# A change to a kernel

A Trainium2 kernel in raw Bass. Each change is traced through the code before it is run; then its result is given, and at the end why.

## The inputs

From the reference program:

~~~python
D_MODEL = 1024
BATCH = 1
SEQ = 256
DEPTH = 1
CHUNK = 64
Q_BLOCK = 128
TOKEN_BLOCK = 128
EPS = 1e-6
SB_HEADS = 8
SB_HEAD_DIM = 64
SB_WIDTH = SB_HEADS * SB_HEAD_DIM
MLA_HEADS = 8
MLA_NOPE_DIM = 64
MLA_ROPE_DIM = 32
MLA_QK_DIM = MLA_NOPE_DIM + MLA_ROPE_DIM
MLA_V_DIM = 64
MLA_Q_RANK = 384
MLA_KV_RANK = 256
MLA_WIDTH = MLA_HEADS * MLA_V_DIM
ROPE_THETA = 10000.0
MIX_WIDTH = SB_WIDTH + MLA_WIDTH
IN_SPLITS = (SB_WIDTH, 2 * SB_WIDTH, 3 * SB_WIDTH,
             3 * SB_WIDTH + MLA_Q_RANK,
             3 * SB_WIDTH + MLA_Q_RANK + MLA_KV_RANK)
IN_PROJ_WIDTH = 3 * SB_WIDTH + MLA_Q_RANK + MLA_KV_RANK + MLA_ROPE_DIM
PEER_HEADS = 8
PEER_N_KEYS = 128
PEER_N_EXPERTS = PEER_N_KEYS * PEER_N_KEYS
PEER_KEY_DIM = 256
PEER_HALF_DIM = PEER_KEY_DIM // 2
PEER_TOPK = 16
DEPTH_2 = 2
GRID_W = 64
CTX_LEN = 256
FOURIER_WIDTH = D_MODEL // 4
FOURIER_GROUPS = 4
FOURIER_GROUP_DIM = FOURIER_WIDTH // FOURIER_GROUPS
DIFF_WIDTH = D_MODEL - FOURIER_WIDTH
def setup_inputs(seed=0):
    out = dict(first_inputs(seed))
    for name, value in second_inputs(seed + 1).items():
        if name != "x":
            out[name + "_2"] = value
    return out
def setup_inputs(seed=0):
    import zlib
    import numpy as np
    out = dict(_drawn_inputs(seed))
    spreads = {}
    factors = {'cq_norm': 5.559,
     'ckv_norm': 3.715,
     'q_norm': 4.879,
     'k_norm': 4.94,
     'sb_out_norm': 4.996,
     'mla_out_norm': 5.003,
     'ffn_norm': 8.0,
     'peer_w_q': 4.932,
     'peer_sub_keys': 4.917,
     'peer_u': 5.431,
     'peer_v': 4.919,
     'mix_norm_g_2': 2.792,
     'ev_lambda_q2_2': 8.0,
     'ev_lambda_k2_2': 8.0,
     'ev_subln_g_2': 25.98,
     'od_pw1_b_2': 43.292,
     'od_dw_b_2': 34.499,
     'od_ln_g_2': 91.336,
     'od_ln_b_2': 200.0,
     'od_pw2_b_2': 156.907,
     'ada_b_2': 3.474,
     'ffn_norm_g_2': 8.0,
     'ev_lambda_q1_2': 6.025,
     'ev_lambda_k1_2': 3.77}
    for name, (base, spread) in spreads.items():
        noise = np.random.default_rng([zlib.crc32(name.encode()), seed]).standard_normal(out[name].shape)
        drawn = base * np.exp(spread * noise) if base else spread * noise
        out[name] = __import__('jax').numpy.asarray(drawn.astype(out[name].dtype))
    for name, factor in factors.items():
        out[name] = (out[name] * factor).astype(out[name].dtype)
    return out
~~~

## The kernel

This version passes the check below. Parts that the changes do not touch are left out, as marked.

~~~python
from contextlib import ExitStack
import numpy as np
import concourse.bass as bass
from concourse import mybir
ALU = mybir.AluOpType
ACT = mybir.ActivationFunctionType
F32 = mybir.dt.float32
F32R = mybir.dt.float32r
I32 = mybir.dt.int32
U32 = mybir.dt.uint32
AX = mybir.AxisListType
P = 128
T = 256
TB = T // P
D = 1024
KC = D // P
EPS = 1e-6
H1 = 8
SBD = 64
# ... lines 20 to 24 left out
H2, VD = 6, 128
S2 = 2 * T
FF = 2816
NF = FF // P
# ... lines 29 to 36 left out
SLOT = 1024
NB = 4
LAMBDA_INIT = 0.2
FF_PEEL, FF_UNROLL, FF_LOOPS = 3, 4, 4
# ... lines 41 to 44 left out
def plan_tiles():
# ... lines 46 to 53 left out
    for layer in range(2):
        if layer:
            t += [("pw1", c) for c in range(16)] + [("pw2", c) for c in range(8)]
        for f in range(NF):
            t += [("a", layer, f), ("b", layer, f)]
            if f:
                t.append(("d", layer, f - 1))
        t.append(("d", layer, NF - 1))
    return t
def attention_rounds():
    for i in range(H1 + 4):
# ... lines 65 to 79 stand in the diff
        order += [("rep", c)] + ([("pw1", c + 3)] if c + 3 < KC else [])
        if c > PE_CONV[0]:
            order.append(("conv", c - 1))
    return order + [("rep", PE_CONV[-1]), ("conv", PE_CONV[-2]), ("mean", 0), ("conv", PE_CONV[-1])]
def plan_groups():
    uq, ukv = ([(what, tb, hf) for hf in range(2) for tb in range(TB)] for what in ("uq", "ukv"))
# ... lines 86 to 113 left out
    g += [("s2", i, c) for i in range(2 * H2) for c in range(2)]
    g += [("rt2", p) for p in range(3)] + [("eo", c) for c in range(4)]
    g.append(("norm", 8))
    g += [(x, 0, f) for f in range(NF) for x in ("fa", "fb")]
    g.append(("norm", 9))
    g += [(what, c) for what, c in conv_order() if what != "rep" and (what, c) not in (("pw1", 0), ("pw1", 1))]
# ... lines 120 to 125 left out
GROUPS = plan_groups()
TILE_NO = {name: n for n, name in enumerate(TILES)}
GROUP_NO = {name: n for n, name in enumerate(GROUPS)}
# ... lines 129 to 146 left out
def at(it, per, value, n):
    v = value(n)
    return v if it is None else it * (value(n + per) - v) + v
# ... lines 150 to 172 left out
def offsets(table):
    at, out = 0, {}
# ... lines 175 to 178 left out
def build(nc, d):
    with ExitStack() as ctx:
        def sb(name, shape, dt=F32):
            return ctx.enter_context(nc.sbuf_tensor(name, shape, dt))
        def sem(name):
            return ctx.enter_context(nc.semaphore(name))
# ... lines 185 to 212 left out
        stat = sb("stat", [P, 2, 8])
        rights = (ms[:, :], rms[:, :], rinv[:, :], sb("right3", [P, T])[:, :])
        psr = [ctx.enter_context(nc.psum_tensor(f"psr{i}", [P, 512], F32)) for i in range(NB)]
        acc_all = ctx.enter_context(nc.psum_tensor("acc_all", [P, 2048], F32))
        acc = [acc_all[:, 512 * i:512 * (i + 1)] for i in range(4)]
# ... lines 218 to 222 left out
        ident, iota = con("ident"), con("iota")
        ntri, nones, mask = con("ntri"), con("nones"), con("mask")
        def cut(spec, base=0):
            out, at = {}, base
# ... lines 227 to 275 left out
        a3_spec = ([("cst2", c2n), ("ctx", 2048), ("hc", 2048), ("kall", H2 * S2), ("vall", 4 * H2 * VD),
                  ("qf", H2 * T), ("rot", H2 * T), ("fT", 2 * T), ("Y", TB * 512), ("ZT", 2 * T),
                  ("E0", 2 * S2), ("E1", 2 * S2), ("aT", 4 * T), ("oT", H2 * T), ("osq", H2 * T),
                  ("orn", H2 * T), ("mix2", 2048), ("fs", 2 * T), ("fg", 2 * T)])
        a3, a3_at = cut(a3_spec), offsets(a3_spec)[0]
        hch, hcl = (nc.alloc_sbuf_tensor_at(name, [P, KC, T], F32R, offset=arena_at + 4 * a3_at[place][0])
                    for name, place in (("hch", "ctx"), ("hcl", "osq")))
        c2 = {k: a3["cst2"][:, a:b] for k, (a, b) in c2o.items()}
        ctxT = a3["ctx"].rearrange("p (c t) -> p c t", t=T)
        hc = a3["hc"].rearrange("p (c t) -> p c t", t=T)
        kall = a3["kall"].rearrange("p (h s) -> p h s", h=H2)
        vall = a3["vall"].rearrange("p (s n) -> p s n", s=4)
        qf = a3["qf"].rearrange("p (h t) -> p h t", h=H2)
        rot = a3["rot"].rearrange("p (h t) -> p h t", h=H2)
# ... lines 290 to 297 stand in the diff
        oT = a3["oT"].rearrange("p (h t) -> p h t", h=H2)
        mix2 = a3["mix2"].rearrange("p (c t) -> p c t", t=T)
        fs = a3["fs"].rearrange("p (b t) -> p b t", b=2)
        fg = a3["fg"].rearrange("p (b t) -> p b t", b=2)
        a4 = cut([("up", KC * UPW), ("cv", 2048), ("cv2", 2048), ("xc", 2048), ("sig", 512),
                  ("diag", len(PE_CONV) * TAPG * P), ("rep", 2 * 4 * REPW)], base=c2n + 4096)
# ... lines 304 to 308 left out
        rep = a4["rep"].rearrange("p (h b n) -> p h b n", h=2, b=4)
        csig = a4["sig"].rearrange("p (b t) -> p b t", b=2)
        tile_ready = [sem(f"tile_ready{i}") for i in range(NS)]
        high_ready = sem("high_ready")
        low_by_pool, low_by_dve = sem("low_by_pool"), sem("low_by_dve")
        tile_used = sem("tile_used")
# ... lines 315 to 320 stand in the diff
        c_high, c_low = sem("c_high"), sem("c_low")
        gated = sem("gated")
        fg_high, fg_low = sem("fg_high"), sem("fg_low")
        bank_full = [sem(f"bank_full{i}") for i in range(NB)]
        bank_drained = [sem(f"bank_drained{i}") for i in range(NB)]
        x_loaded = [sem(f"x_loaded{q}") for q in range(4)]
# ... lines 327 to 330 left out
        act_step, dve_step = sem("act_step"), sem("dve_step")
# ... lines 332 to 357 left out
        ada_used = sem("ada_used")
        ada_in = [sem(f"ada_in{i}") for i in range(2)]
        c_spread = sem("c_spread")
        ada_ready = sem("ada_ready")
        x_added = sem("x_added")
        rotated = sem("rotated")
# ... lines 364 to 369 stand in the diff
        conv_sum = sem("conv_sum")
        centred = sem("centred")
        silued = sem("silued")
        final = sem("final")
        o_done, o_moved = sem("o_done"), sem("o_moved")
        mo_done, mo_moved = sem("mo_done"), sem("mo_moved")
# ... lines 376 to 384 left out
        def used(eng, n, it=None, per=0):
            eng.wait_ge(tile_used, at(it, per, split_no, n + 1))
        def split_high(n, it=None, per=0):
            eng, q = nc.scalar, split_no(n)
            s, u = use(n, NS)
            eng.wait_ge(tile_ready[s], at(it, per, lambda m: 16 * (m // NS + 1), n))
            if q >= 2:
                eng.wait_ge(tile_used, at(it, per, split_no, n) - 1)
            nc.scalar.activation(wh[:, q % 2, :], ring[:, s, :], ACT.Copy).then_inc(high_ready, 1)
        def split_low(eng, n, it=None, per=0):
            q = split_no(n)
            eng.wait_ge(high_ready, at(it, per, split_no, n) + 1)
            if q >= 2:
                eng.wait_ge(tile_used, at(it, per, split_no, n) - 1)
# ... lines 399 to 401 left out
        def low_ready(eng, n, it=None, per=0):
            if by_pool(TILES[n]):
                eng.wait_ge(low_by_pool, at(it, per, pool_no, n) + 1)
            else:
                eng.wait_ge(low_by_dve, at(it, per, dve_no, n) + 1)
        def is_split(n):
            return n < len(TILES) and TILES[n][0] in BY_POOL + BY_DVE
        def full(eng, name):
            b = GROUP_NO[name] % NB
            if name in LAST_TILE:
                used(eng, LAST_TILE[name])
            else:
                eng.wait_ge(bank_full[b], bank_fills(name))
            return psr[b]
        def drains(ins, name):
            return ins.then_inc(bank_drained[GROUP_NO[name] % NB], 1)
        def drained(eng, name):
            b, u = use(GROUP_NO[name], NB)
            eng.wait_ge(bank_drained[b], u + 1)
# ... lines 421 to 426 stand in the diff
            def __init__(self, eng, s):
                self.eng, self.s, self.n = eng, s, 0
            def do(self, ins):
                ins.then_inc(self.s, 1)
                self.n += 1
                self.eng.wait_ge(self.s, self.n)
        def over_ff(eng, step):
            for f in range(FF_PEEL):
                step(f)
            with eng.Fori(0, FF_LOOPS) as it:
                for i in range(FF_UNROLL):
                    step(FF_PEEL + i, it)
            for f in range(FF_PEEL + FF_UNROLL * FF_LOOPS, NF):
# ... lines 440 to 443 left out
        def _(sp):
# ... lines 445 to 448 left out
            def released(n, it=None, per=0):
                kind, c = TILES[n][0:2]
                if is_split(n):
                    low_ready(sp, n, it, per)
                elif kind == "sk":
                    full(sp, ("ss", 1, 2 * c + 1))
                elif kind == "wo" and c < 4:
                    sp.wait_ge(wo_first, c + 1)
                elif kind == "wo":
# ... lines 458 to 460 left out
            def load(n, it=None, per=0):
                name = TILES[n]
                if n >= NS:
                    released(n - NS, it, per)
# ... lines 465 to 531 left out
        def _(pe):
            mm = nc.tensor.matmul
            g_at = [0]
            def bank(name):
# ... lines 536 to 538 left out
                if u:
                    pe.wait_ge(bank_drained[b], u)
                return psr[b]
            def fills(ins, name):
                ins.then_inc(bank_full[GROUP_NO[name] % NB], 1)
# ... lines 544 to 555 left out
            def raw_product(n, out, width, start=True, sums=None, turn=0):
# ... lines 557 to 560 left out
                for k in range(KC):
                    if sums is not None and k % 2 == 0:
                        pe.wait_ge(squares, squares_before(sums) + k // 2 + 1)
# ... lines 564 to 568 left out
                        pe.wait_ge(raw_low, 4 * turn + k // 2 + 1)
# ... lines 570 to 589 left out
            def split_product(n, products, starts=(), low_first=False, it=None, per=0, turn=None, weights_move=False,
                              release=True):
                b = split_no(n) % 2
                def one(out, w, a, start=False, stop=False):
                    a, w = (w, a) if weights_move else (a, w)
                    return mm(out, w, a, start=start, stop=stop, skip_group_check=True)
                pe.wait_ge(high_ready, at(it, per, split_no, n) + 1)
                for q, (out, cols, hi, lo) in enumerate(products):
                    if turn is not None and q % 2 == 0 and q < KC:
                        pe.wait_ge(h_low, 4 * turn + q // 2 + 1)
                    one(out, wh[:, b, cols], hi, start=(q in starts))
                    if not low_first:
                        one(out, wh[:, b, cols], lo)
                low_ready(pe, n, it, per)
                for out, cols, hi, lo in products:
                    if low_first:
                        one(out, wh[:, b, cols], lo)
                    last = one(out, wl[:, b, cols], hi, stop=True)
                if release:
                    last.then_inc(tile_used, 1)
                return last
            def chunk(k, width=P):
                return slice(k * P, k * P + width)
# ... lines 613 to 621 left out
            def split_tokens(tiles, width, blocks):
                at_k, starts = 0, range(0)
                for n in tiles:
                    per = SLOT // width
# ... lines 626 to 635 left out
            def h_parts(k):
                return hh[:, k, :], hl[:, k, :]
            def wide_product(n, ps, it=None, per=0, turn=None):
                b = split_no(n) % 2
                pe.wait_ge(high_ready, at(it, per, split_no, n) + 1)
                for k in range(KC):
                    if turn is not None and k % 2 == 0:
                        pe.wait_ge(h_low, 4 * turn + k // 2 + 1)
                    mm(ps[:, :], wh[:, b, chunk(k)], hb[:, k, :, :], start=(k == 0), stop=False, skip_group_check=True)
                low_ready(pe, n, it, per)
                for k in range(KC):
                    last = mm(ps[:, 0:T], wl[:, b, chunk(k)], hh[:, k, :], start=False, stop=(k == KC - 1), skip_group_check=True)
                last.then_inc(tile_used, 1)
# ... lines 649 to 716 left out
            for i, new, one, two_, three, four in attention_rounds():
# ... lines 718 to 751 left out
                if four is not None:
# ... lines 753 to 755 left out
                    outputs(acc[3], lambda tb: vt[:, tb, four, :], two["PT"][:, four % 2, :], four).then_inc(mo_done, 1)
# ... lines 757 to 794 left out
            def expert_in_wide():
                t0, g0 = TILE_NO["u", UT], GROUP_NO["uw", UT]
                with pe.Fori(0, UT // NB) as it:
                    for i in range(NB):
                        b, ub = use(g0 + i, NB)
                        pe.wait_ge(bank_drained[b], it + ub)
                        wide_product(t0 + i, psr[b], it, NB)
                g_at[0] += UT
            def expert_in():
                t0, g0 = TILE_NO["u", 0], GROUP_NO["u", 0]
                with pe.Fori(0, UT // 2 // NB) as it:
                    for i in range(NB):
                        b, ub = use(g0 + i, NB)
                        pe.wait_ge(bank_drained[b], it + ub)
# ... lines 809 to 834 left out
            sums = [bank(("vs", q)) for q in range(4)]
            def expert_out(it=None, first=False):
                for j in range(KC):
# ... lines 838 to 840 left out
                    pe.wait_ge(high_ready, at(it, KC, split_no, n) + 1)
# ... lines 842 to 888 left out
            for c in range(2):
                for n, m in enumerate(("ct", "nst")):
# ... lines 891 to 906 left out
            for c in range(1, 3):
                split_features("ek", c, [(("k", c), h_parts), (("kc", c), hc_parts)])
            banks = [(what, parts, bank((what, "B"))) for what, parts in (("v2", h_parts), ("vc", hc_parts))]
            split_tokens([TILE_NO["ev", m] for m in range(2)], 256,
                         [(ps[:, tb * T:(tb + 1) * T], what, parts, tb) for what, parts, ps in banks for tb in range(TB)])
            split_tokens([TILE_NO["ev", 2 + m] for m in range(4)], 512,
                         [(acc[2 * s + tb][:, :], (s, tb), parts, tb) for s, parts in enumerate((hc_parts, h_parts))
                          for tb in range(TB)])
            pe.wait_ge(rotated, 2)
            for what, i in diff_order():
                hd, tb = i // 2, i % 2
                if what == "s2":
                    for c in range(2):
                        ps = bank(("s2", i, c))
                        fills(mm(ps[:, :], qf[64 * c:64 * c + 64, hd, tb * P:(tb + 1) * P],
                                 kall[64 * c:64 * c + 64, hd, :], start=True, stop=True), ("s2", i, c))
                elif what == "aT":
                    if i == 0:
                        pe.wait_ge(values_in, 4)
                    if i >= 2:
# ... lines 927 to 933 stand in the diff
                        pe.wait_ge(o2_moved, i)
                    pe.wait_ge(aT_moved, 2 * i + 2)
                    for s in range(4):
# ... lines 937 to 943 stand in the diff
                        last = mm(acc[3][:, n:n + 2], osq[:, i, tb * P:(tb + 1) * P], ones[:, 0:2], start=True, stop=True,
                                  skip_group_check=True)
                    last.then_inc(o_summed, 1)
            for p_ in range(3):
                ps = bank(("rt2", p_))
                pe.wait_ge(o_spread, p_ + 1)
                fills(mm(ps[:, :], ones, a3["orn"][:, p_ * 512:(p_ + 1) * 512], start=True, stop=True), ("rt2", p_))
# ... lines 951 to 956 left out
            def ffn(layer):
                per = 3 * FF_UNROLL
                def up(what, f, it, turn=None):
                    n = TILE_NO[what, layer, f]
                    b, ub = use(GROUP_NO["f" + what, layer, f], NB)
                    pe.wait_ge(bank_drained[b], at(it, 2 * FF_UNROLL, lambda g: g // NB, GROUP_NO["f" + what, layer, f]))
# ... lines 963 to 969 stand in the diff
                    split_product(TILE_NO["d", layer, f],
                                  [(acc[c // 2][:, (c % 2) * T:(c % 2 + 1) * T], chunk(c), fgh[:, f % 2, :], fgl[:, f % 2, :])
                                   for c in range(KC)], range(0, KC, 2) if f == 0 else (), it=it, per=per)
                def last_down():
                    n = TILE_NO["d", layer, NF - 1]
                    b, f = split_no(n) % 2, (NF - 1) % 2
                    pe.wait_ge(fg_low, NF * (layer + 1))
                    pe.wait_ge(high_ready, split_no(n) + 1)
                    low_ready(pe, n)
                    for c in range(KC):
                        out = acc[c // 2][:, (c % 2) * T:(c % 2 + 1) * T]
                        mm(out, wh[:, b, chunk(c)], fgh[:, f, :], start=False, stop=False, skip_group_check=True)
                        mm(out, wh[:, b, chunk(c)], fgl[:, f, :], start=False, stop=False, skip_group_check=True)
                        last = mm(out, wl[:, b, chunk(c)], fgh[:, f, :], start=False, stop=True, skip_group_check=True)
                        if c % 2:
                            last.then_inc(pair_done if c < KC - 1 else tile_used, 1)
                def step(f, it=None):
                    up("a", f, it, turn=(3, 5)[layer] if f == 2 else None)
# ... lines 988 to 992 left out
                g_at[0] += 2 * NF
            ffn(0)
            pe.wait_ge(diagonals, 2 * len(PE_CONV))
            def replicas(c):
# ... lines 997 to 1000 left out
                for b in range(4):
                    if n:
                        pe.wait_ge(rep_moved, 4 * (n - 1) + b + 1)
                    for r in range(4):
                        last = mm(acc[b][32 * r:32 * r + 32, 0:REPW], ident[:, 32 * b:32 * b + 32],
# ... lines 1006 to 1046 left out
        def _(act):
# ... lines 1048 to 1079 left out
            def rootof(k):
                if k >= BY_LOGS:
# ... lines 1082 to 1086 left out
                    else:
                        drains(log, ("norm", k))
# ... lines 1089 to 1091 left out
                    A(rinv[:, :], rms[:, :], ACT.Exp, scale=-0.5).then_inc(root, 1)
# ... lines 1093 to 1100 left out
            def inverse_to_bank(k):
                if k >= BY_LOGS:
                    A(psr[GROUP_NO["norm", k] % NB][:, T:2 * T], rms[:, :], ACT.Exp, scale=-0.5).then_inc(inverse_moved, 1)
                    return
                act.wait_ge(inverted, IN_BANK.index(k) + 1)
                A(psr[GROUP_NO["norm", k] % NB][:, T:2 * T], rinv[:, :], ACT.Copy).then_inc(inverse_moved, 1)
# ... lines 1107 to 1111 left out
            def silu_and_lambda():
                act.wait_ge(small_loaded, 48)
                A(csil[:, :, :], par("cc").rearrange("p (k n) -> p k n", k=KC), ACT.Silu).then_inc(c_silu, 1)
                ps = full(act, ("lam",))
                drains(A(small[:, 2:4], ps[:, 0:2], ACT.Exp), ("lam",))
            def h_highs(turn, shift=None, pieces=range(4)):
                for q in pieces:
                    act.wait_ge(h_made, 4 * turn + q + 1)
# ... lines 1120 to 1132 left out
            def latent_ready(what):
                for hf in range(2):
                    for tb in range(TB):
# ... lines 1136 to 1143 left out
                        drains(ins, (what, tb, hf))
# ... lines 1145 to 1148 left out
            for c in IN_ORDER:
# ... lines 1150 to 1171 left out
                drains(ins, ("in", c))
# ... lines 1173 to 1189 left out
            for i, new, one, two_, three, four in attention_rounds():
                if two_ is not None:
                    drained(act, ("t", two_))
                    A(two["dd"][:, two_ % 2, :], two["la"][:, two_ % 2, :], ACT.Exp).then_inc(weights_in, 1)
# ... lines 1194 to 1204 left out
                    drains(ins, ("s", two_))
                if three is not None:
# ... lines 1207 to 1209 left out
                    drains(A(two["PT"][:, three % 2, :], ps[:, 0:ATT], ACT.Copy), ("pT", three))
# ... lines 1211 to 1219 left out
                if new is not None:
                    ps = full(act, ("qkT", new))
                    drains(A(qkT[0:QKD, new, :], ps[0:QKD, :], ACT.Copy), ("qkT", new))
                if three is not None and three % 2:
                    act.wait_ge(o_done, three + 1)
                    A(sbT[:, three // 2, :], acc[1][:, 0:T], ACT.Copy).then_inc(o_moved, 1)
# ... lines 1226 to 1228 left out
                if four is not None and four % 2:
                    act.wait_ge(mo_done, four + 1)
                    A(mlaT[:, four // 2, :], acc[3][:, 0:T], ACT.Copy).then_inc(mo_moved, 1)
# ... lines 1232 to 1245 left out
            for c in range(2, 8):
                highs_after(("pq", 2 * c), ("pq", 2 * c + 1))
                ps = full(act, ("pq", c))
                drains(A(qT[:, 2 * c:2 * c + 2, :], ps[:, :], ACT.Copy), ("pq", c))
            split_high(TILE_NO["u", 0])
            split_high(TILE_NO["u", 1])
            for tb in range(TB):
                for q in range(4):
                    ps = full(act, ("ss", tb, q))
                    drains(A(sc[:, tb, 4 * q:4 * q + 4, :], ps[:, :].rearrange("p (m n) -> p m n", n=NKEY), ACT.Copy),
                           ("ss", tb, q))
            g0, t0 = GROUP_NO["u", 0], TILE_NO["u", 0]
            def activate(it):
                for i in range(NB):
# ... lines 1260 to 1264 left out
                    A(arena[:, bass.ds(it * (NB * 512) + i * 512, 512)], psr[b][:, :], ACT.Gelu).then_inc(bank_drained[b], 1)
            def gelu_pair(c, it=None):
                for n in (c, c + 1):
                    b, ub = use(GROUP_NO["uw", n], NB)
                    act.wait_ge(bank_drained[b], ub + 1 if it is None else it + (ub + 1))
                part = arena[:, c * T:(c + 2) * T] if it is None else arena[:, bass.ds(it * (NB * T) + c * T, 2 * T)]
                A(part, part, ACT.Gelu).then_inc(activated, 1)
            def activate_wide(first, it=None):
                for i in range(NB):
# ... lines 1274 to 1278 left out
                    A(rights[i], psr[GROUP_NO["uw", c] % NB][:, T:2 * T], ACT.Copy).then_inc(right_moved, 1)
# ... lines 1280 to 1282 left out
            for tb, (lo, hi) in enumerate(((0, 3), (3, turns // 2))):
# ... lines 1284 to 1286 left out
                A(r_b[:, :, :], r_b[:, :, :], ACT.Exp).then_inc(router_exp, 1)
            for n in range(2):
                ps = full(act, ("rt", n))
                A(rT[:, 3, n * P:(n + 1) * P], ps[:, 2 * P:3 * P], ACT.Copy, scale=-1.0)
                drains(A(rT[:, 0:3, n * P:(n + 1) * P], ps[:, 0:3 * P].rearrange("p (q t) -> p q t", q=3), ACT.Copy),
# ... lines 1292 to 1335 left out
            for half in range(2):
                drains(A(vtok[:, half, :], full(act, ("vs", half))[:, :], ACT.Copy), ("vs", half))
# ... lines 1338 to 1349 left out
            for c in range(1, 3):
                if c == 2:
                    highs_after(("eq", 2 * c), ("eq", 2 * c + 1))
                    ps = full(act, ("q", c))
                    drains(A(qf[:, 2 * c:2 * c + 2, :], ps[:, :].rearrange("p (h t) -> p h t", h=2), ACT.Copy), ("q", c))
# ... lines 1355 to 1358 left out
            drains(A(fT[:, :, :], ps[:, :].rearrange("p (h t) -> p h t", h=2), ACT.Copy), ("f", 0))
            rootof(7)
            for tb in range(TB):
                ps = full(act, ("fy", tb))
                drains(A(Y[:, tb, :], ps[:, :], ACT.Copy), ("fy", tb))
            act.wait_ge(normed, 5)
            A(hch[:, :, :], hc, ACT.Copy).then_inc(hc_high, 1)
            ps = full(act, ("k", 0))
            drains(A(kall[:, 0:2, T:S2], ps[:, :].rearrange("p (h t) -> p h t", h=2), ACT.Copy), ("k", 0))
            ps = full(act, ("fz", 0))
            drains(A(ZT[:, :, :], ps[:, :].rearrange("p (h t) -> p h t", h=2), ACT.Copy), ("fz", 0))
            for c in range(3):
                highs_after(("ek", 2 * c))
                if c == 0:
                    ps = full(act, ("fw", 0))
                    drains(A(mix2[:, 6:8, :], ps[:, :].rearrange("p (h t) -> p h t", h=2), ACT.Copy), ("fw", 0))
                highs_after(("ek", 2 * c + 1))
                if c:
                    ps = full(act, ("k", c))
                    drains(A(kall[:, 2 * c:2 * c + 2, T:S2], ps[:, :].rearrange("p (h t) -> p h t", h=2), ACT.Copy), ("k", c))
                ps = full(act, ("kc", c))
                drains(A(kall[:, 2 * c:2 * c + 2, 0:T], ps[:, :].rearrange("p (h t) -> p h t", h=2), ACT.Copy), ("kc", c))
            highs_after(("ev", 0), ("ev", 1))
            for what, s in (("v2", 2), ("vc", 0)):
                ps = full(act, (what, "B"))
                drains(A(vall[:, s:s + 2, 512:768], ps[:, :].rearrange("p (b n) -> p b n", b=2), ACT.Copy), (what, "B"))
            highs_after(("ev", 2), ("ev", 3))
            used(act, TILE_NO["ev", 5])
            for s in range(4):
                A(vall[:, s, 0:512], acc[s][:, :], ACT.Copy).then_inc(values_in, 1)
            for what, i in diff_order():
                if what == "s2":
                    b = i % 2
# ... lines 1392 to 1402 stand in the diff
                        act.wait_ge(o2_made, i // 2 - 1)
                    A(aT[i // 2 % 2][:, :, (i % 2) * P:(i % 2 + 1) * P],
                      acc[i % 2][:, :].rearrange("p (s t) -> p s t", s=4), ACT.Copy).then_inc(aT_moved, 1)
                elif what == "o2":
                    act.wait_ge(o2_made, i + 1)
                    A(osq[:, i, :], acc[2][:, 0:T], ACT.Square)
                    A(oT[:, i, :], acc[2][:, 0:T], ACT.Copy).then_inc(o2_moved, 1)
            act.wait_ge(o_summed, H2)
            inverse_root(small[:, 20:32], small[:, 8:20], acc[3][:, 0:4 * H2:2], VD).then_inc(o_root, 1)
            def ffn(layer):
                per = 3 * FF_UNROLL
                def ahead(name, it):
                    n = TILE_NO[name] + 2
                    if n <= TILE_NO["d", layer, NF - 1]:
                        split_high(n, it, per)
                def step(f, it=None):
                    b = GROUP_NO["fa", layer, f] % NB
                    raw = f < 2 and it is None
                    if raw:
                        turn, shift = (3, 5)[layer], mod(layer, 3)
# ... lines 1423 to 1426 left out
                        drained(act, ("fa", layer, f))
                        A(fs[:, f, :], fs[:, f, :], ACT.Silu, bias=small[:, 8 + f:9 + f]).then_inc(silued_raw, 1)
                        if f == 0:
                            ahead(("b", layer, 0), it)
                        if f == 0:
                            h_highs(turn, shift, (0,))
                        act.wait_ge(gated, NF * layer + f + 1)
                        A(fgh[:, f, :], fg[:, f, :], ACT.Copy).then_inc(fg_high, 1)
                        if f == 0:
                            h_highs(turn, shift, (1,))
                            ahead(("a", layer, 1), it)
                            h_highs(turn, shift, (2, 3))
# ... lines 1439 to 1447 stand in the diff
                    if f >= 2:
                        used(act, TILE_NO["d", layer, f - 2], it, per)
                    A(fgh[:, f % 2, :], fg[:, f % 2, :], ACT.Copy).then_inc(fg_high, 1)
                    if f:
                        ahead(("d", layer, f - 1), it)
                over_ff(act, step)
# ... lines 1454 to 1482 left out
            def replicas(c):
# ... lines 1484 to 1486 left out
                for b in range(4):
                    act.wait_ge(rep_made, 4 * n + b + 1)
                    A(rep[:, n % 2, b, :], acc[b][:, 0:REPW], ACT.Copy).then_inc(rep_moved, 1)
            for what, c in conv_order():
# ... lines 1491 to 1494 left out
                elif what == "conv":
                    ps = full(act, ("conv", c))
                    drains(A(cv[:, c, :], ps[:, 0:T], ACT.Identity, bias=par("dw_b")[:, c:c + 1]), ("conv", c))
# ... lines 1498 to 1500 left out
            for q in range(4):
# ... lines 1502 to 1505 left out
                A(cv[:, 2 * q:2 * q + 2, :], xc[:, 2 * q:2 * q + 2, :], ACT.Silu).then_inc(silued, 1)
# ... lines 1507 to 1515 left out
        def _(dve):
            V = nc.vector
            st = Steps(dve, dve_step)
            TT, TS, STT = V.tensor_tensor, V.tensor_scalar, V.scalar_tensor_tensor
            def norm(k, n=D, out=None):
# ... lines 1521 to 1524 left out
                if k in IN_BANK:
                    TS(ms[:, :], ps[:, 0:T], 1.0 / n, EPS, ALU.mult, ALU.add).then_inc(mean_made, 1)
# ... lines 1527 to 1530 left out
                drains(TS(ms[:, :], ps[:, 0:T], 1.0 / n, EPS, ALU.mult, ALU.add), ("norm", k))
# ... lines 1532 to 1538 left out
            def normalise(turn, gain, shift=None, between={}, inverse=None, k=None):
                def piece(q):
# ... lines 1541 to 1544 left out
                    for c in (2 * q, 2 * q + 1):
                        ins = STT(out=h[:, c, :], in0=x[:, c, :], scalar=gain[:, c:c + 1], in1=source,
                                  op0=ALU.mult, op1=ALU.mult)
                        if c == 7 and k is not None:
                            drains(ins, ("norm", k))
# ... lines 1550 to 1552 left out
                def low(q):
                    dve.wait_ge(h_high, 4 * turn + q + 1)
# ... lines 1555 to 1582 left out
            def raw_lows(turn, gain, q):
                dve.wait_ge(raw_high, 4 * turn + q + 1)
# ... lines 1585 to 1588 left out
            def shift_low(turn, shift):
                dve.wait_ge(shift_high, turn)
# ... lines 1591 to 1621 left out
            lam_s = small[:, 5:6]
# ... lines 1623 to 1647 left out
            for n, (src, gname) in enumerate(((qt, "q_norm"), (kt, "k_norm"))):
                what = ("uq", "ukv")[n]
                for tb in range(TB):
                    for hf in range(2):
                        drained(dve, (what, tb, hf))
# ... lines 1653 to 1660 left out
                TS(hm, hm, 1.0 / QKD, EPS, ALU.mult, ALU.add).then_inc(head_ms, 1)
# ... lines 1662 to 1672 left out
                TT(x2, rm[:, 2, :, :, :], rm[:, 3, :, :, :], ALU.add).then_inc(qk_ready, 1)
            for i, new, one, two_, three, four in attention_rounds():
                if two_ is not None:
# ... lines 1676 to 1684 left out
                    TS(e[:, P:ATT], e[:, P:ATT], sm(b, 7), None, ALU.mult).then_inc(probs, 1)
                if one is not None:
                    ps = full(dve, ("t", one))
                    drained(dve, ("z", one))
                    drains(TT(two["la"][:, one % 2, :], ps[:, 0:ATT], two["dd"][:, one % 2, :], ALU.add), ("t", one))
                if new is not None:
# ... lines 1691 to 1697 left out
                    drains(TT(two["dd"][:, b, :], ps[:, 0:ATT], sp_, ALU.subtract), ("z", new))
                if one is not None:
# ... lines 1700 to 1704 left out
                    TS(stat[:, b, 2:4], stat[:, b, 0:2], -QKD ** -0.5, None, ALU.mult).then_inc(neg_max, 1)
# ... lines 1706 to 1709 left out
            for c in range(4):
                ps = full(dve, ("wo", c))
                xs = x[:, 2 * c:2 * c + 2, :]
                drains(TT(xs, ps[:, :].rearrange("p (c t) -> p c t", c=2), xs, ALU.add), ("wo", c))
# ... lines 1714 to 1722 left out
            for c in range(2):
                ps = full(dve, ("pq", c))
                drains(TT(qT[:, 2 * c:2 * c + 2, :], ps[:, :].rearrange("p (c t) -> p c t", c=2),
# ... lines 1726 to 1783 left out
            def biases():
# ... lines 1785 to 1787 left out
                TT(ada[:, :, 0], ada[:, :, 0], ada_b, ALU.add).then_inc(ada_ready, 1)
# ... lines 1789 to 1799 left out
            for c in range(UT, J):
                dve.wait_ge(right_moved, c - UT + 1)
                drains(TT(arena[:, c * T:(c + 1) * T], psr[GROUP_NO["uw", c] % NB][:, 0:T], rights[c % NB], ALU.add),
# ... lines 1803 to 1813 left out
            def onto(it, i):
# ... lines 1815 to 1817 left out
                TT(part, psr[b][:, :].rearrange("p (g n) -> p n g", g=GB), part, ALU.mult)\
                    .then_inc(bank_drained[b], 1)
# ... lines 1820 to 1852 left out
            for half in range(2):
                drains(V.tensor_copy(vtok[:, 2 + half, :], full(dve, ("vs", 2 + half))[:, :]), ("vs", 2 + half))
            shift_low(1, mod(0, 0))
            for q in range(4):
                ps = full(dve, ("vt", q))
                xs = x[:, 2 * q:2 * q + 2, :]
                drains(TT(xs, ps[:, :].rearrange("p (c t) -> p c t", c=2), xs, ALU.add), ("vt", q))
# ... lines 1860 to 1868 left out
            for m in range(4):
                used(dve, TILE_NO["eq", m])
                raw_shift(small[:, 8 + m:9 + m], acc[m])
                st.do(TT(qf[:, m, :], acc[m][:, 0:T], rinv[:, :], ALU.mult))
                st.do(TS(qf[:, m, :], qf[:, m, :], small[:, 8 + m:9 + m], None, ALU.add))
# ... lines 1874 to 1876 left out
            modulate(ctxT, hc, gsc[:, 0, :], mod(0, 0, 1), normed)
            for n in range(2):
# ... lines 1879 to 1881 left out
                src = (qf, kall[:, :, T:S2])[n]
                for r in range(0, P, 64):
                    V.tensor_copy(rot[r:r + 32, :, :], src[r + 32:r + 64, :, :])
                    ins = V.tensor_copy(rot[r + 32:r + 64, :, :], src[r:r + 32, :, :])
                    if n == 0 and r == 0:
                        dve.wait_ge(hc_high, 1)
                        TT(hcl[:, :, :], hc, hch[:, :, :], ALU.subtract).then_inc(hc_low, 1)
                st.do(ins)
                TT(rot[:, :, :], rot[:, :, :], c2["sin"].unsqueeze(1).broadcast_to([P, H2, T]), ALU.mult)
                st.do(TT(src, src, c2["cos"].unsqueeze(1).broadcast_to([P, H2, T]), ALU.mult))
# ... lines 1892 to 1898 stand in the diff
                        ps = full(dve, ("s2", i, c))
# ... lines 1900 to 1914 stand in the diff
            for p_ in range(3):
                part = slice(4 * p_, 4 * p_ + 4)
                TT(roots[:, part, :], ident.unsqueeze(1).broadcast_to([P, 4, P]),
                   small[:, 20 + 4 * p_:24 + 4 * p_].unsqueeze(2).broadcast_to([P, 4, P]), ALU.mult).then_inc(o_spread, 1)
            for p_ in range(3):
                piece = slice(p_ * 512, (p_ + 1) * 512)
                ps = full(dve, ("rt2", p_))
                drains(STT(out=a3["mix2"][:, piece], in0=a3["oT"][:, piece], scalar=subln, in1=ps[:, :],
                           op0=ALU.mult, op1=ALU.mult), ("rt2", p_))
            shift_low(2, mod(0, 3))
            for c in range(4):
                ps = full(dve, ("eo", c))
                for m in range(2):
                    f = 2 * c + m
                    ins = STT(out=x[:, f, :], in0=ps[:, m * T:(m + 1) * T], scalar=mod(0, 2)[:, f:f + 1],
                              in1=x[:, f, :], op0=ALU.mult, op1=ALU.add)
                drains(ins, ("eo", c))
# ... lines 1932 to 1937 left out
            def ffn(layer):
                per = 3 * FF_UNROLL
                def rescale_a(f):
                    b = GROUP_NO["fa", layer, f] % NB
                    used(dve, TILE_NO["a", layer, f])
                    raw_shift(small[:, 8 + f:9 + f], psr[b])
                    drains(TT(fs[:, f, :], psr[b][:, 0:T], rinv[:, :], ALU.mult), ("fa", layer, f))
                def step(f, it=None):
# ... lines 1946 to 1951 stand in the diff
                        def rescale_b():
                            used(dve, TILE_NO["b", layer, f])
                            raw_shift(small[:, 10 + f:11 + f], psr[bb])
                            drains(TT(fg[:, f, :], psr[bb][:, 0:T], rinv[:, :], ALU.mult), ("fb", layer, f))
                        def gate():
                            drained(dve, ("fb", layer, f))
                            dve.wait_ge(silued_raw, 2 * layer + f + 1)
                            STT(out=fg[:, f, :], in0=fg[:, f, :], scalar=small[:, 10 + f:11 + f], in1=fs[:, f, :],
                                op0=ALU.add, op1=ALU.mult).then_inc(gated, 1)
                        def gated_low():
                            dve.wait_ge(fg_high, q)
                            TT(fgl[:, f, :], fg[:, f, :], fgh[:, f, :], ALU.subtract).then_inc(fg_low, 1)
# ... lines 1964 to 1968 left out
                                gated_low()
                                raw_low_parts(TILE_NO["b", layer, 1])
                            normalise((3, 5)[layer], gsc[:, (2, 4)[layer], :], mod(layer, 3),
                                      {0: gate, 1: second, 2: lambda: split_low(nc.vector, TILE_NO["d", layer, 0])})
                        else:
                            rescale_b()
# ... lines 1975 to 1983 stand in the diff
                    TT(fgl[:, f % 2, :], fg[:, f % 2, :], fgh[:, f % 2, :], ALU.subtract).then_inc(fg_low, 1)
                over_ff(dve, step)
                split_low(nc.vector, TILE_NO["d", layer, NF - 1])
                if layer == 0:
                    shift_low(3, mod(1, 0))
                for f in range(KC):
                    if f < KC - 2:
                        dve.wait_ge(pair_done, 3 * layer + f // 2 + 1)
                    else:
                        used(dve, TILE_NO["d", layer, NF - 1])
                    STT(out=x[:, f, :], in0=acc[f // 2][:, (f % 2) * T:(f % 2 + 1) * T],
                        scalar=mod(layer, 5)[:, f:f + 1], in1=x[:, f, :], op0=ALU.mult, op1=ALU.add)\
# ... lines 1996 to 2010 left out
            def gate(c):
                if c < 2:
                    used(dve, TILE_NO["pw1", 2 * c + 1])
                    for m in range(2):
                        n = 2 * m + c
                        raw_shift(small[:, 8 + n:9 + n], acc[2 * c + m], pb[:, 2 * c + m:2 * c + m + 1])
                    TT(csig[:, c, :], acc[2 * c + 1][:, 0:T], rinv[:, :], ALU.mult).then_inc(rescaled, 1)
                    up = upad[:, c, PADL:PADL + T]
                    st.do(TT(up, acc[2 * c][:, 0:T], rinv[:, :], ALU.mult))
                    dve.wait_ge(gates, c + 1)
                    STT(out=up, in0=up, scalar=small[:, 8 + c:9 + c], in1=csig[:, c, :], op0=ALU.add, op1=ALU.mult)\
# ... lines 2022 to 2025 left out
                drains(STT(out=upad[:, c, PADL:PADL + T], in0=ps[:, 0:T], scalar=pb[:, 2 * c:2 * c + 1],
                           in1=csig[:, c % 2, :], op0=ALU.add, op1=ALU.mult), ("pw1", c))
            chunks = range(PE_CONV[0])
            def convolve(k0, k1):
                n = len(chunks)
                with dve.Fori(k0, k1) as k:
                    for i, c in enumerate(chunks):
                        dve.wait_ge(dve_step, k * n + (st.n + i - k0 * n - n + 1))
                        STT(out=cv[:, c, :], in0=upad[:, c, bass.ds(k, T)], scalar=dw[:, bass.ds(k + c * CONV, 1)],
                            in1=cv[:, c, :], op0=ALU.mult, op1=ALU.add).then_inc(dve_step, 1)
# ... lines 2036 to 2038 left out
            for c in chunks:
# ... lines 2040 to 2043 left out
                TS(cv[:, c, :], upad[:, c, 0:T], dw[:, c * CONV:c * CONV + 1], par("dw_b")[:, c:c + 1],
                   ALU.mult, ALU.add).then_inc(dve_step, 1)
# ... lines 2046 to 2054 left out
            drains(TS(ms[:, :], ps[:, 0:T], 1.0 / D, None, ALU.mult), ("mean", 0))
# ... lines 2056 to 2075 left out
            for c in range(4):
# ... lines 2077 to 2081 left out
                drains(ins, ("pw2", c))
                drained(dve, ("pw2", c))
                xs = x[:, 2 * c:2 * c + 2, :]
                TT(xs, xs, cv2[:, 2 * c:2 * c + 2, :], ALU.add).then_inc(x_added, 1)
# ... lines 2086 to 2098 left out
        def _(pool):
# ... lines 2100 to 2123 left out
            pool.dma_start(a3["cst2"], d["consts2"]).then_inc(late_loaded, 16)
            pool.dma_start(a3["ctx"], d["ctx"]).then_inc(late_loaded, 16)
# ... lines 2126 to 2251 left out
~~~

## The check

Each version is built for the chip and then run in the instruction-level simulator with its race detector on. The run must end, and the outputs must be finite and agree with the reference within bounds. A version can fail by a data race, a semaphore race, a deadlock, NaN or inf, wrong values, a read of memory that it has not written, or a refusal by the build. The simulator fills memory that was never written with NaN and refuses most reads of bytes that still belong to an earlier tile. The race detector takes semaphore waits and drains, with what follows from them, as order. Queue order serves between TensorE's matmuls and transposes, except in the row-tile case below; on another engine it does not order a compute instruction's write after an earlier compute instruction's read, whatever the distance. It also counts as data races, when nothing orders them, two engines on one PSUM bank and 32-partition quadrant, reads included; two matmuls from different row tiles of one tiling mode into one bank and quadrant; and two Pool instructions in which different Q7 cores both read or both write the same 16 partitions, the cores being counted from each operand's start partition. A wait on an engine's compute instruction covers its earlier compute instructions. Most reads of SBUF or PSUM bytes last written under another tensor's name are refused, padding included.

## Change 1, to the kernel above

~~~diff
--- before.py
+++ after.py
@@ -65,15 +65,17 @@
         yield i, (i if i < H1 else None), (i - 1 if 1 <= i <= H1 else None), (i - 2 if 2 <= i < H1 + 2 else None),\
             (i - 3 if 3 <= i < H1 + 3 else None), (i - 4 if i >= 4 else None)
 def diff_order():
-    for i in range(2 * H2 + 5):
+    for i in range(2 * H2 + 6):
         if i < 2 * H2:
             yield "s2", i
-        if 2 <= i < 2 * H2 + 2:
-            yield "aT", i - 2
-        if i % 2 == 0 and 4 <= i < 2 * H2 + 3:
-            yield "o2", (i - 4) // 2
-        if i % 2 == 0 and i >= 6:
-            yield "sums", (i - 6) // 2
+        if 1 <= i <= 2 * H2:
+            yield "scale", i - 1
+        if 3 <= i < 2 * H2 + 3:
+            yield "aT", i - 3
+        if i % 2 and 5 <= i < 2 * H2 + 4:
+            yield "o2", (i - 5) // 2
+        if i % 2 and i >= 7:
+            yield "sums", (i - 7) // 2
 def conv_order():
     order = [("pw1", c) for c in range(PE_CONV[0] + 3)]
     for c in PE_CONV[:-1]:
@@ -290,8 +292,8 @@
         fT = a3["fT"].rearrange("p (c t) -> p c t", c=2)
         Y = a3["Y"].rearrange("p (b n) -> p b n", b=TB)
         ZT = a3["ZT"].rearrange("p (c t) -> p c t", c=2)
-        E01 = [[a3[k][:, b * S2:(b + 1) * S2] for b in range(2)] + [a3[last]]
-               for k, last in (("E0", "fs"), ("E1", "fg"))]
+        E01 = [[a3[k][:, b * S2:(b + 1) * S2] for b in range(2)] + [a3[third], a3["hc"][:, c * S2:(c + 1) * S2]]
+               for c, (k, third) in enumerate((("E0", "fs"), ("E1", "fg")))]
         aT = [a3["aT"].rearrange("p (s t) -> p s t", s=4), a3["rot"][:, 0:4 * T].rearrange("p (s t) -> p s t", s=4)]
         osq = a3["osq"].rearrange("p (h t) -> p h t", h=H2)
         roots = a3["orn"].rearrange("p (n t) -> p n t", t=P)
@@ -315,6 +317,8 @@
         h_made = sem("h_made")
         h_high, h_low = sem("h_high"), sem("h_low")
         hc_high, hc_low = sem("hc_high"), sem("hc_low")
+        a_right, b_right = sem("a_right"), sem("b_right")
+        b_summed, silu_made = sem("b_summed"), sem("silu_made")
         right_moved, activated = sem("right_moved"), sem("activated")
         wo_first = sem("wo_first")
         pair_done = sem("pair_done")
@@ -364,6 +368,7 @@
         values_in = sem("values_in")
         neg_max2 = sem("neg_max2")
         diff_probs = sem("diff_probs")
+        lambda_rows, e1_scaled = sem("lambda_rows"), sem("e1_scaled")
         aT_made, aT_moved = sem("aT_made"), sem("aT_moved")
         o2_made, o2_moved = sem("o2_made"), sem("o2_moved")
         o_summed, o_root, o_spread = sem("o_summed"), sem("o_root"), sem("o_spread")
@@ -421,6 +426,9 @@
         def peer_added(eng):
             for q in range(4):
                 drained(eng, ("vt", q))
+        def up_no(layer, f, it=None):
+            n = (NF - 2) * layer + f - 1
+            return n if it is None else it * FF_UNROLL + n
         def sm(b, k):
             return stat[:, b, k:k + 1]
         class Steps:
@@ -927,7 +935,7 @@
                         pe.wait_ge(aT_moved, i - 1)
                     pe.wait_ge(diff_probs, i + 1)
                     for s in range(4):
-                        last = nc.tensor.transpose(acc[i % 2][:, s * P:(s + 1) * P], E01[0][i % 3][:, s * P:(s + 1) * P], ident)
+                        last = nc.tensor.transpose(acc[i % 2][:, s * P:(s + 1) * P], E01[0][i % 4][:, s * P:(s + 1) * P], ident)
                     last.then_inc(aT_made, 1)
                 elif what == "o2":
                     if i:
@@ -937,7 +945,7 @@
                         last = mm(acc[2][:, 0:T], vall[:, s, i * VD:(i + 1) * VD], aT[i % 2][:, s, :],
                                   start=(s == 0), stop=(s == 3), skip_group_check=True)
                     last.then_inc(o2_made, 1)
-                else:
+                elif what == "sums":
                     pe.wait_ge(o2_moved, i + 1)
                     for tb in range(TB):
                         n = 2 * (2 * i + tb)
@@ -963,7 +971,7 @@
                     if f < 2 and it is None:
                         raw_product(n, psr[b], T + 2, sums=(8, 11)[layer] if (what, f) == ("a", 0) else None, turn=(2, 4)[layer])
                         return
-                    split_product(n, [(psr[b][:, 0:T], chunk(k), *h_parts(k)) for k in range(KC)], (0,), it=it, per=per, turn=turn)
+                    wide_product(n, psr[b], it, per, turn)
                 def down(f, it):
                     q = NF * layer + f
                     pe.wait_ge(fg_low, q + 1 if it is None else it * FF_UNROLL + (q + 1))
@@ -1392,11 +1400,15 @@
                     act.wait_ge(neg_max2, i + 1)
                     for c in range(2):
                         ps = full(act, ("s2", i, c))
-                        if i >= 3 and c == 0:
-                            act.wait_ge(aT_made, i - 2)
-                            act.wait_ge(diff_probs, i - 2)
-                        drains(A(E01[c][i % 3], ps[:, :], ACT.Exp, scale=SBD ** -0.5,
+                        if i >= 4 and c == 0:
+                            act.wait_ge(aT_made, i - 3)
+                            act.wait_ge(diff_probs, i - 3)
+                        drains(A(E01[c][i % 4], ps[:, :], ACT.Exp, scale=SBD ** -0.5,
                                  bias=sm(b, 2 + c), accum_out=sm(b, 4 + c)), ("s2", i, c))
+                elif what == "scale":
+                    act.wait_ge(lambda_rows, i + 1)
+                    drained(act, ("s2", i, 1))
+                    A(E01[1][i % 4], E01[1][i % 4], ACT.Copy, scale=sm(i % 2, 7)).then_inc(e1_scaled, 1)
                 elif what == "aT":
                     act.wait_ge(aT_made, i + 1)
                     if i >= 4:
@@ -1439,9 +1451,13 @@
                         else:
                             ahead(("d", layer, 0), it)
                         return
+                    used(act, TILE_NO["a", layer, f], it, per)
+                    A(rights[0], psr[b][:, T:2 * T], ACT.Copy).then_inc(a_right, 1)
                     ahead(("a", layer, f), it)
-                    used(act, TILE_NO["a", layer, f], it, per)
-                    A(fs[:, f % 2, :], psr[b][:, 0:T], ACT.Silu).then_inc(bank_drained[b], 1)
+                    act.wait_ge(bank_drained[b], at(it, 2 * FF_UNROLL, lambda g: g // NB + 1, GROUP_NO["fa", layer, f]))
+                    A(fs[:, f % 2, :], fs[:, f % 2, :], ACT.Silu).then_inc(silu_made, 1)
+                    used(act, TILE_NO["b", layer, f], it, per)
+                    A(rights[1], psr[GROUP_NO["fb", layer, f] % NB][:, T:2 * T], ACT.Copy).then_inc(b_right, 1)
                     ahead(("b", layer, f), it)
                     q = NF * layer + f + 1
                     act.wait_ge(gated, q if it is None else it * FF_UNROLL + q)
@@ -1892,7 +1908,7 @@
                 ins = TT(src, src, rot[:, :, :], ALU.add)
                 ins.then_inc(rotated, 1)
                 dve.wait_ge(rotated, n + 1)
-            for i in range(2 * H2 + 1):
+            for i in range(2 * H2 + 2):
                 if i < 2 * H2:
                     b = i % 2
                     for c in range(2):
@@ -1900,15 +1916,20 @@
                         ins = V.reduce_max(sm(b, c), ps[:, :], AX.X)
                     st.do(ins)
                     TS(stat[:, b, 2:4], stat[:, b, 0:2], -SBD ** -0.5, None, ALU.mult).then_inc(neg_max2, 1)
-                if i >= 1:
+                if 1 <= i <= 2 * H2:
                     n = i - 1
                     b = n % 2
                     drained(dve, ("s2", n, 0))
                     drained(dve, ("s2", n, 1))
+                    if n >= 2:
+                        dve.wait_ge(diff_probs, n - 1)
                     st.do(V.reciprocal(stat[:, b, 6:8], stat[:, b, 4:6]))
-                    st.do(TT(sm(b, 7), sm(b, 7), lam_s, ALU.mult))
-                    e0, e1 = E01[0][n % 3], E01[1][n % 3]
-                    st.do(TS(e1, e1, sm(b, 7), None, ALU.mult))
+                    TT(sm(b, 7), sm(b, 7), lam_s, ALU.mult).then_inc(lambda_rows, 1)
+                if i >= 2:
+                    n = i - 2
+                    b = n % 2
+                    e0, e1 = E01[0][n % 4], E01[1][n % 4]
+                    dve.wait_ge(e1_scaled, n + 1)
                     STT(out=e0, in0=e0, scalar=sm(b, 6), in1=e1, op0=ALU.mult, op1=ALU.subtract)\
                         .then_inc(diff_probs, 1)
             dve.wait_ge(o_root, 1)
@@ -1946,6 +1967,8 @@
                     ga, gb = GROUP_NO["fa", layer, f], GROUP_NO["fb", layer, f]
                     ba, bb = ga % NB, gb % NB
                     if f > 1:
+                        dve.wait_ge(a_right, up_no(layer, f, it))
+                        TT(fs[:, f % 2, :], psr[ba][:, 0:T], rights[0], ALU.add).then_inc(bank_drained[ba], 1)
                         split_low(nc.vector, TILE_NO["d", layer, f - 1], it, per)
                     q = NF * layer + f + 1
                     if f < 2 and it is None:
@@ -1975,9 +1998,11 @@
                             gate()
                             gated_low()
                         return
-                    dve.wait_ge(bank_drained[ba], at(it, 2 * FF_UNROLL, lambda g: g // NB + 1, ga))
-                    used(dve, TILE_NO["b", layer, f], it, per)
-                    TT(fg[:, f % 2, :], psr[bb][:, 0:T], fs[:, f % 2, :], ALU.mult).then_inc(bank_drained[bb], 1)
+                    dve.wait_ge(b_right, up_no(layer, f, it))
+                    TT(psr[bb][:, T:2 * T], psr[bb][:, 0:T], rights[1], ALU.add).then_inc(b_summed, 1)
+                    dve.wait_ge(b_summed, up_no(layer, f, it))
+                    dve.wait_ge(silu_made, up_no(layer, f, it))
+                    TT(fg[:, f % 2, :], psr[bb][:, T:2 * T], fs[:, f % 2, :], ALU.mult).then_inc(bank_drained[bb], 1)
                     dve.wait_ge(bank_drained[bb], at(it, 2 * FF_UNROLL, lambda g: g // NB + 1, gb))
                     nc.vector.nop().then_inc(gated, 1)
                     dve.wait_ge(fg_high, q if it is None else it * FF_UNROLL + q)
~~~

### Trace

1. Hunks in order.
- `diff_order`: 18 rounds, a new "scale" entry, aT, o2 and sums one round later.
- `E01`: fourth buffers in `a3["hc"]`, columns 0:512 and 512:1024.
- Semaphores `a_right`, `b_right`, `b_summed`, `silu_made`, `lambda_rows`, `e1_scaled`; helper `up_no`.
- PE: `i % 4`, `elif what == "sums"`, and `wide_product` for f >= 2.
- ACT: reuse distance 4, "scale" multiplies E1 by `sm(b, 7)`; the ffn copies right halves into `rights[0]` (ms) and `rights[1]` (rms), with Silu in place on `fs`.
- DVE: the lambda product signals, the difference runs one round later; the ffn adds left and right halves, the b sum going to `psr[bb][:, T:2T]`.

2. Does every consumer see the right order entries? For i = 0..17: s2 0..11; scale 0..11 at i = 1..12; aT 0..11 at i = 3..14; o2 0..5 at i = 5,7,..,15; sums 0..5 at i = 7,..,17. PE has branches s2, aT, o2, sums and skips scale. ACT has s2, scale, aT, o2 and skips sums. DVE runs i = 0..13: reduces 0..11, reciprocals 0..11, differences 0..11. The counts agree.

3. Can the attention part lock up? Take round j = 6. PE issues s2(6) after the drains of s2(4), then aT(3), which needs `diff_probs` 4. DVE gives that in its round 5, after `e1_scaled` 4, which is ACT scale(3) in ACT round 4. Scale(3) needs `lambda_rows` 4 from DVE round 4's second block, which needs only the drains of s2(3). ACT's s2(6) waits `aT_made` 3, from PE aT(2) in PE round 5. ACT aT(4), in round 7, waits `o2_made` 1, from PE o2(0) in round 5, which needs `aT_moved` 2 from ACT rounds 3 and 4. At the end, DVE round 13 does difference 11, waiting for `e1_scaled` 12 from ACT round 12; PE aT(11) stands in round 14. Every edge points to an earlier round or an earlier place in the same round.

4. Is a reused E buffer free? Exp 4 overwrites `E01[c][0]`. It waits `aT_made` 1 (the transposes of E0 number 0) and `diff_probs` 1 (the difference that read e1 number 0). Scale writes e1 in place after `drained(act, ("s2", i, 1))`, so its read is behind Exp's completion. The difference waits `e1_scaled` n+1, and that covers Exp on e0 too.

5. Do the two-deep stat columns survive the longer pipeline? The reciprocal n writes columns 6:8 of stat b. The last readers are difference n-2, closed by `dve.wait_ge(diff_probs, n - 1)`, and ACT scale n-2, whose `e1_scaled` n-1 DVE awaited before that difference. Columns 4:6: Exp i overwrites what reciprocal i-2 read in DVE round i-1, and `neg_max2` i+1 is signalled in round i. Columns 2:4: DVE's rewrite for i follows `drained` on s2(i-2) in round i-1. Column 7 is made after the waited reciprocal. All ordered.

6. What about the hc bytes? `hc` is 2048 wide and `(c+1)*S2` reaches 1024, in bounds and under the same arena name. Readers of the finished hc: ACT's `A(hch[:, :, :], hc, ...)` and DVE's hcl subtraction. PE's context products take `hc_parts`, whose separate tensors lie at "ctx" and "osq"; osq plus orn holds hcl, clear of hc. Exp 3 waits `neg_max2` 4 from DVE, which had waited `hc_high` and issued the subtraction earlier, so both reads are covered. `a4` starts at c2n + 4096, behind hc. Whether the left-out Pool lines load anything into hc cannot be seen.

7. Is ACT Copy with a [P,1] scale legal? The Trainium skill's page "ScalarE: Activation LUTs" gives scale and bias as immediates or per-partition pointer operands. No bias pointer is passed. Nothing blocks it.

8. Does the wide product compute the same? `wh` against `hb[:, k, :, :]` puts high·high on the left and high·low on the right; `wl` against `hh` adds to the left. Left plus right is the former three-term sum. The first matmul starts over all 512 columns, so an earlier DVE write in T:2T is overwritten. It waits `h_low` when turn is given at f = 2, and each tile still gives one `tile_used`. hb's aliasing with hh and hl is in left-out lines, though the expert phase already uses it.

9. Counts. `a_right`, `b_right`, `b_summed`, `silu_made` each rise 20 times per layer (f = 2..21). `up_no(0, 2)` = 1; f = 3+i in the loop gives 4·it + 2 + i; f = 19 gives 18; f = 21 gives 20; layer 1 begins at 21. `bank_drained[b]` gets one increment per group; the loop adds 8 groups, 2 per bank, matching `at(it, 2 * FF_UNROLL, ...)`.

10. Follow one ffn step, f = 5. ACT waits for tile a, copies the right half, splits the high part of d4 (which needs tile a5 used, already true), then waits on the drain. DVE, past `fg_high` of f = 4, waits `a_right`, adds into fs, drains, then splits d4 low with its high ready. ACT does Silu, waits for b5, copies right, splits a6. PE's b5 needs its high part, made by ahead of d3 in step 4. DVE then takes `b_right` and `silu_made`. PE's down(4) needs d4's low part, given before DVE blocks on b. No cycle appears.

11. Bank conflicts or overwrites? On bank a, ACT's read precedes DVE's through `a_right`. On bank b, DVE's write to T:2T follows ACT's read through `b_right`, and the multiply waits `b_summed`. Each TT has one PSUM input and fp32 output. PE refills only after `bank_drained`. `rights[0]` is rewritten after ACT saw the drain from the add that read it; `rights[1]` after `gated`, which follows the b sum. `fs[:, f % 2, :]` was last read by the multiply at f-2, whose `bank_drained[bb]` DVE awaited; at f = 2 and f = 3 the raw gate's read lies behind `fg_high`.

12. Do ms and rms still hold a live value? The raw steps and `rescale_*` use `rinv`, not these two. Norm 8's read of rms precedes the rescale results that ACT awaited at f = 0. At norm 9 ACT writes rms after `gated`. Left-out norm lines could hold another reader, but none is visible.

13. Weighing: every visible slot, count and wait closes. The riskiest new access is Exp into `hc`, closed by `neg_max2` 4 behind the hcl subtraction; next is the use of ms and rms as scratch, closed by the `bank_drained` and `gated` waits. The remaining doubt lies in left-out Pool and norm lines. The forecast is a pass.

Verdict before the run: it passes the check (chance of passing: 84 in 100).

### Result

The version passed the check. It also gave the right result on a Trainium2 chip.

## Why change 1 passed

A near version failed with a data race:

~~~text
RaceCondition: Single-core race (core 0)
WRITE(stat) without proper synchronization with prior op READ(stat) which is DVE instruction #1223, but this WRITE is only synchronized with DVE instructions through #1221.
[cut]
~~~

From that version to this one:

~~~diff
--- before.py
+++ after.py
@@ -1922,4 +1922,6 @@
                     drained(dve, ("s2", n, 0))
                     drained(dve, ("s2", n, 1))
+                    if n >= 2:
+                        dve.wait_ge(diff_probs, n - 1)
                     st.do(V.reciprocal(stat[:, b, 6:8], stat[:, b, 4:6]))
                     TT(sm(b, 7), sm(b, 7), lam_s, ALU.mult).then_inc(lambda_rows, 1)
~~~

The easiest place to break is the two-deep `stat`. The difference now runs one round after its reciprocal, so in DVE round n+1 `V.reciprocal(stat[:, b, 6:8], ...)` for n overwrites the `sm(b, 6)` that difference n-2 read in round n, on the same engine. By the task's statement, queue order there does not order a write after an earlier read.

In rounds up to 11 the waited reduce, `st.do(ins)`, stands between the two and covers the read. Round 12 has no reduce. Reciprocal 11 follows difference 9, both with b = 1, and the `drained` waits reach ACT's Exp 11, whose own waits, besides its filled bank, are `neg_max2` 12, `aT_made` 8 and `diff_probs` 8. `dve.wait_ge(diff_probs, n - 1)`, here 10, is difference 9's own increment and orders the pair.

The near version lacks that wait. Its message names a DVE read of `stat` at #1223 and order only through #1221. Likely #1221 is the waited reciprocal 10, then comes the lambda product, then #1223 is difference 9; the message does not name the writer. The detector's rule comes from the task's statement, the race from the message. The chip result is for the version with the wait; the near version on a chip is not run.

The trace in hindsight. Step 5 decided it: it named the reciprocal's overwrite of columns 6:8 and closed it with `dve.wait_ge(diff_probs, n - 1)`, the line the near version lacks. It did not say that the wait is needed only in round 12, where no reduce is left. Step 3 is false in one clause: the block that gives `lambda_rows` 4 does not need only the drains of s2(3). It also waits `diff_probs` 2 and stands on DVE behind the waited reduce of s2(4). Both come from an earlier round or an earlier place in the same one, so its conclusion stands. Step 13 ranked Exp into `hc` as the riskiest access, ahead of this pair. Steps 6, 8 and 12 leaned on left-out lines: Pool loads, the aliasing of `hb`, other readers of `ms` and `rms`. The pass shows no fault there in the simulated run, and the chip run gave the right result.

To carry over. When a software pipeline on one engine gains a round, check each two-deep scratch column for a completion wait between its last read and its rewrite, above all in the tail rounds where a waited instruction that covered the pair no longer runs.
